# A change to a kernel

A Trainium2 kernel in Tile. Each change is traced through the code before it is run; then its result is given, and at the end why.

## The inputs

From the reference program:

~~~python
D_MODEL = 2048
BATCH = 1
SEQ = 256
DEPTH = 1
CHUNK = 64
D_MIX = D_MODEL
D_CONV = D_MIX // 2
CONV_GROUPS = 16
D_RWKV = D_MIX - D_CONV
RWKV_HEAD = 64
N_RWKV_HEADS = D_RWKV // RWKV_HEAD
CONV_WIDTH = 31
D_DECAY_LORA = 64
D_AAA_LORA = 64
D_GATE_LORA = 160
N_GROUPS = 4
EXPERTS_PER_GROUP = 8
N_EXPERTS = N_GROUPS * EXPERTS_PER_GROUP
TOP_K = 2
D_EXPERT = 512
MOE_BLOCK = 128
RMS_EPS = 1e-6
LN_EPS = 1e-5
GN_EPS = 64e-5
D_IN = 2 * D_CONV + 3 * D_RWKV + D_DECAY_LORA + D_AAA_LORA + D_GATE_LORA
D_SHIFT = D_IN - 2 * D_CONV
kernel_name = 'hybrid_conformer_rwkv7_hmoe_block'
_drawn_inputs = setup_inputs
def setup_inputs(seed: int = 0) -> dict:
    key = jax.random.key(seed)
    ks = jax.random.split(key, 28)
    f32 = jnp.float32
    L = DEPTH
    def nrm(k, shape, scale):
        return jax.random.normal(k, shape, f32) * scale
    return {
        'x': nrm(ks[0], (BATCH, SEQ, D_MODEL), 1.0),
        'norm_mix': 1.0 + nrm(ks[1], (L, D_MODEL), 0.02),
        'w_in': nrm(ks[2], (L, D_MODEL, D_IN), D_MODEL ** -0.5),
        'conv_dw': nrm(ks[3], (L, CONV_WIDTH, D_CONV), CONV_WIDTH ** -0.5),
        'conv_b': nrm(ks[4], (L, D_CONV), 0.02),
        'conv_ln_g': 1.0 + nrm(ks[5], (L, D_CONV), 0.02),
        'conv_ln_b': nrm(ks[6], (L, D_CONV), 0.02),
        'shift_mu': jax.random.uniform(ks[7], (L, D_SHIFT), f32),
        'w0': -1.0 + nrm(ks[8], (L, D_RWKV), 0.5),
        'w_lora_up': nrm(ks[9], (L, D_DECAY_LORA, D_RWKV), 0.1 * D_DECAY_LORA ** -0.5),
        'a0': nrm(ks[10], (L, D_RWKV), 0.5),
        'a_lora_up': nrm(ks[11], (L, D_AAA_LORA, D_RWKV), 0.1 * D_AAA_LORA ** -0.5),
        'g_lora_up': nrm(ks[12], (L, D_GATE_LORA, D_RWKV), D_GATE_LORA ** -0.5),
        'k_k': 0.85 + nrm(ks[13], (L, D_RWKV), 0.05),
        'k_a': 1.0 + nrm(ks[14], (L, D_RWKV), 0.05),
        'r_k': nrm(ks[15], (L, N_RWKV_HEADS, RWKV_HEAD), 0.1),
        'gn_g': 1.0 + nrm(ks[16], (L, D_RWKV), 0.02),
        'gn_b': nrm(ks[17], (L, D_RWKV), 0.02),
        'w_out': nrm(ks[18], (L, D_MIX, D_MODEL), D_MIX ** -0.5),
        'norm_ffn': 1.0 + nrm(ks[19], (L, D_MODEL), 0.02),
        'router_group_w': nrm(ks[20], (L, D_MODEL, N_GROUPS), D_MODEL ** -0.5),
        'router_group_b': nrm(ks[21], (L, N_GROUPS), 0.01),
        'router_expert_w': nrm(ks[22], (L, D_MODEL, N_EXPERTS), D_MODEL ** -0.5),
        'router_expert_b': nrm(ks[23], (L, N_EXPERTS), 0.01),
        'expert_w_gate': nrm(ks[24], (L, N_EXPERTS, D_MODEL, D_EXPERT), D_MODEL ** -0.5),
        'expert_w_up': nrm(ks[25], (L, N_EXPERTS, D_MODEL, D_EXPERT), D_MODEL ** -0.5),
        'expert_w_down': nrm(ks[26], (L, N_EXPERTS, D_EXPERT, D_MODEL), D_EXPERT ** -0.5),
        'norm_final': 1.0 + nrm(ks[27], (D_MODEL,), 0.02),
    }
def setup_inputs(seed=0):
    import zlib
    import numpy as np
    out = dict(_drawn_inputs(seed))
    spreads = {}
    factors = {'conv_ln_b': 2.809,
     'w_lora_up': 5.41,
     'k_k': 10.438,
     'gn_g': 3.181,
     'gn_b': 7.865,
     'router_group_b': 21.486,
     'router_expert_b': 12.391,
     'norm_final': 7.984,
     'conv_b': 2.779,
     'conv_ln_g': 3.537,
     'norm_ffn': 3.079}
    for name, (base, spread) in spreads.items():
        noise = np.random.default_rng([zlib.crc32(name.encode()), seed]).standard_normal(out[name].shape)
        drawn = base * np.exp(spread * noise) if base else spread * noise
        out[name] = __import__('jax').numpy.asarray(drawn.astype(out[name].dtype))
    for name, factor in factors.items():
        out[name] = (out[name] * factor).astype(out[name].dtype)
    return out
~~~

## The kernel

This version passes the check below. Parts that the changes do not touch are left out, as marked.

~~~python
import math
import numpy as np
import concourse.bass as bass
import concourse.tile as tile
import concourse.bacc as bacc
from concourse import mybir
from concourse.bass_utils import run_bass_kernel_spmd
F32 = mybir.dt.float32
F32R = mybir.dt.float32r
F16 = mybir.dt.float16
BF16 = mybir.dt.bfloat16
U8 = mybir.dt.uint8
I32 = mybir.dt.int32
AF = mybir.ActivationFunctionType
OP = mybir.AluOpType
AX = mybir.AxisListType
PSUM = bass.MemoryType.PSUM
D = 2048
T = 256
DC = 1024
NE = 32
CW = 31
LAM = math.exp(-0.5)
CEN = 0.5 * 128 * LAM
O_R, O_K, O_V, O_L = 2 * DC, 3 * DC, 4 * DC, 5 * DC
CAP = 64
NORM = -400
TAPS = -2500
LOW = -1500
GATHER = -24
STARTS = (0, 4, 1, 2, 5, 3, 6)
LORA = ((0, 6), (6, 5), (11, 5))
PSTART = ("l0", "l1", "l2", "l3", "s0", "s1", "s2", "s3", "l4", "l5", "b", *(f"l{k}" for k in range(6, 16)))
TOKENS = ((0, 4), (4, 4), (8, 4), (12, 2), (14, 2))
WSLOT = {4: "ylb", 5: "yla", 6: 0, 7: 1}
RING = 1024
NA, NB, ND, NEX = 6, 6, 3, 1
NXE = 3
CHAIN = 400
QUARTERS = [(512 * i, 512) for i in range(4)]
LAST = QUARTERS[:3] + [(1536, 256), (1792, 256)]
FINAL = [(i, slice(a, b)) for i in range(2) for a, b in ((0, 512), (512, 1024), (1024, 2048))]
def ORDER(A, B, C, D, E):
    return C[0:3] + B + A[0:2] + C[3:] + D + A[2:4] + E + A[4:]
BIG = 65536.0
PC = ["mu_r", "mu_k", "mu_v", "w0", "a0", "k_k", "k_a", "r_k", "gn_g", "gn_b",
      "conv_b", "ln_g", "ln_b"]
PCI = {n: i for i, n in enumerate(PC)}
INPUTS = ["xT", "w_in", "w_out", "pc", "dw", "mul", "nmix", "nffn_c", "wa_up", "g_up1", "g_up2",
          "rw", "rb", "nffn_p", "nfin", "w_lo", "w_outr", "w_gate", "w_up", "w_down"]
def bcast_rows(ap, n):
    return bass.AP(tensor=ap.tensor, offset=ap.offset, ap=[[0, 128], [1, n]])
class Parts:
    def __init__(self, tiles, n):
        self.tiles, self.n = tiles, n
    def __getitem__(self, k):
        n = self.n
        if isinstance(k, slice):
            return self.tiles[k.start // n][:, k.start % n:(k.stop - 1) % n + 1]
        return self.tiles[k // n][:, k % n]
class Block:
    def __init__(self, tc, ins, out, taps=None):
        self.tc = tc
        self.nc = tc.nc
        self.__dict__.update(ins)
        self.out = out
        self.taps = taps or {}
    def tap(self, name, ap):
        if name in self.taps:
            self.nc.gpsimd.dma_start(self.taps[name], ap)
    def first_consts(self):
        nc, P = self.nc, self.cst
        V = nc.vector
        self.ones = self.fcst.tile([128, 128], F32, name="ones")
        V.memset(self.ones, 1.0)
        self.ident = P.tile([128, 128], F32, name="ident")
        V.memset(self.ident, 1.0)
        nc.gpsimd.affine_select(self.ident, self.ident, pattern=[[-1, 128]], compare_op=OP.is_equal, fill=0.0,
                                base=0, channel_multiplier=1)
        col = P.tile([128, 5], F32, name="ccol")
# ... lines 81 to 83 left out
        self.nmix_s = self.fcst.tile([128, 16], F32, name="nmix_s")
        nc.scalar.dma_start(self.nmix_s, self.nmix)
    def const_tiles(self):
        nc, P = self.nc, self.cst
        V, G = nc.vector, nc.gpsimd
        t = lambda shape, dt, name: self.fcst.tile(shape, dt, name=name)
        scr = self.ypool.tile([128, D], F32, tag="mix", name="scr")
        used = 0
        def ts(shape, dt, name):
            nonlocal used
            n = math.prod(shape[1:])
            v = scr[:, used:used + n]
            used += n
            v = v if dt == F32 else v.bitcast(dt)
            return v if len(shape) == 2 else v.rearrange("p (a b) -> p a b", a=shape[1])
        def select(out, pattern, base, cm, op):
            G.affine_select(out, out, pattern=pattern, compare_op=op, fill=0.0, base=base,
                            channel_multiplier=cm)
        ident = self.ident
        self.blk = t([128, 128], F32, "blk")
        blkm = ts([128, 128], F32, "blkm")
# ... lines 105 to 110 left out
        self.cent = t([128, 128], F32, "cent")
        V.tensor_sub(self.cent, ident, blkm)
        f = ts([128, 4, 128], F32, "mkf")
        V.memset(f, 1.0)
        for i in range(4):
            select(f[:, i], [[1, 128]], 0, -1, OP.is_gt if i % 2 == 0 else OP.is_ge)
        self.mkP = t([128, 4, 128], U8, "mkP")
        V.tensor_copy(self.mkP, f)
# ... lines 119 to 127 left out
        G.iota(pp, pattern=[[0, 1]], base=0, channel_multiplier=1)
        V.tensor_tensor(jj2, jj, pp.to_broadcast([128, 128]), op=OP.bitwise_xor)
        xl = ts([128, 128], F32, "xl")
        V.tensor_mul(xl, jj2, low)
# ... lines 132 to 134 left out
        V.tensor_single_scalar(self.mkB1T, xu, 1.0, op=OP.is_equal)
# ... lines 136 to 142 left out
        self.iota64 = P.tile([128, 64], F32, name="iota64")
# ... lines 144 to 149 left out
    def small_loads(self):
        nc, P = self.nc, self.fcst
        q = nc.gpsimd
        def ld(name, shape, src):
            x = P.tile(shape, F32, name=name)
            self.after(q.dma_start(x, src), self.gate_in)
            return x
        self.mul_s = ld("mul_s", [128, 3], self.mul)
        self.pc_s = ld("pc_s", [128, len(PC), 8], self.pc)
        self.dw_s = ld("dw_s", [128, CW, 8], self.dw)
        self.nffnp_s = self.per.tile([128, 16], F32, name="nffnp_s")
        self.after(q.dma_start(self.nffnp_s, self.nffn_p), self.gate_in)
        self.rw_s = ld("rw_s", [128, 16, 36], self.rw)
        self.nffnc_s = ld("nffnc_s", [128, 16], self.nffn_c)
        self.rb_s = ld("rb_s", [128, 36], bcast_rows(self.rb, 36))
        V = nc.vector
        self.omul = P.tile([128, 3], F32, name="omul")
        V.tensor_scalar(self.omul, self.mul_s, -1.0, 1.0, op0=OP.mult, op1=OP.add)
        self.omu = P.tile([128, 3, 8], F32, name="omu")
        V.tensor_scalar(self.omu, self.pc_s[:, 0:3], -1.0, 1.0, op0=OP.mult, op1=OP.add)
        self.hw0 = P.tile([128, 2, 8], F32, name="hw0")
        V.tensor_scalar(self.hw0, self.pc_s[:, PCI["w0"]:PCI["a0"] + 1], 0.5, None, op0=OP.mult)
        V.tensor_scalar(self.dw_s, self.dw_s, 0.5, None, op0=OP.mult)
        self.hka = P.tile([128, 2, 8], F32, name="hka")
        V.tensor_scalar(self.hka[:, 0], self.pc_s[:, PCI["k_a"]], 0.5, None, op0=OP.mult)
        V.tensor_scalar(self.hka[:, 1], self.pc_s[:, PCI["k_a"]], -0.5, 1.0, op0=OP.mult, op1=OP.add)
        self.hgn = P.tile([128, 8], F32, name="hgn")
        V.tensor_scalar(self.hgn, self.pc_s[:, PCI["gn_g"]], -0.5, None, op0=OP.mult)
        self.hln = P.tile([128, 2, 8], F32, name="hln")
        V.tensor_scalar(self.hln, self.pc_s[:, PCI["ln_g"]:PCI["ln_b"] + 1], 0.5, None, op0=OP.mult)
    def after(self, inst, other, sync=True):
        kind = mybir.DependencyClass.Sync if sync else mybir.DependencyClass.NoSync
        self.tc.add_manual_dep(inst.ins, other.ins.name,
                               mybir.DependencyInfo(kind, mybir.DependencyReason.DATA), reason="order")
    def xt(self, k):
        return self.xT_s[k // 8][:, k % 8]
    def pcol(self, name, p):
        return self.pc_s[:, PCI[name], p:p + 1]
    def mm(self, *a, **k):
        self.nc.tensor.matmul(*a, **k)
    def bank(self, pool, shape, tag, **k):
        n = 1
        for s in shape[1:]:
            n *= s
        b = pool.tile([128, 512], F32, tag=tag, name=tag)
        v = b[:, 0:n]
        if len(shape) == 3:
            v = v.rearrange("p (a b) -> p a b", a=shape[1])
        return v
    def chunk(self, src, slot=None):
        n, w = src.shape[1:]
        if isinstance(slot, int):
            c = self.wlast[:, slot]
        else:
            pool, tag = (self.ypool, slot) if slot else (self.ring, "w")
            c = pool.tile([128, 2048], F32, tag=tag, name="w")
        v = c[:, 0:n * w].rearrange("p (a b) -> p a b", a=n)
        self.nc.sync.dma_start(v, src)
        return v
    def split(self, view):
        nc = self.nc
        hi = self.spl.tile([128, 4, 256], F32R, tag="hi", name="hi")
        lo = self.spl.tile([128, 4, 256], F32R, tag="lo", name="lo")
        hi, lo = (t[:, 0:view.shape[1], 0:view.shape[2]] for t in (hi, lo))
        nc.scalar.activation(hi, view, AF.Copy)
        nc.vector.tensor_sub(lo, view, hi.bitcast(F32))
        return hi, lo
    def proj(self, rows, k0, nk, xh, xl, x0, slot=None):
        cols = (0, 128)
        accs = [self.bank(self.pacc, [128, 256], "acc") for _ in cols]
        for b in range(0, nk, 8):
            nb = min(8, nk - b)
            with self.tc.high_priority(offset=2000):
                c = self.chunk(rows[:, k0 + b:k0 + b + nb], slot)
            for g in range(0, nb, 4):
                ng = min(4, nb - g)
                with self.tc.high_priority(offset=2000):
                    hi, lo = self.split(c[:, g:g + ng, :])
                for ci, cc in enumerate(cols):
# ... lines 229 to 236 left out
    def norm_in(self):
        nc = self.nc
        V, A = nc.vector, nc.scalar
        warm = self.tmp.tile([128, 1], F32, tag="t", name="warm")
        A.activation(warm, self.c_rms, AF.Sqrt)
        x = lambda k, n: self.xT_s[k // 8][:, k % 8:k % 8 + n]
        wl = []
        for step in STARTS:
            if step < 4:
                nc.sync.dma_start(x(4 * step, 4), self.xT[step])
            else:
                k, n = LORA[step - 4]
                c = self.chunk(self.w_lo[:, k:k + n])
                wl += [c[:, j] for j in range(n)]
        xn = [self.rwkv_parts(i, F32, "y") for i in range(2)]
        ss = self.bank(self.pmm, [128, 2], "mm")
        la = [self.bank(self.pacc, [128, 288], "acc") for _ in range(2)]
        sqs = []
        for g in range(4):
            for k in range(4 * g, 4 * g + 4):
                V.tensor_scalar(xn[k // 8][k % 8], self.xt(k), self.nmix_s[:, k:k + 1], None, op0=OP.mult)
            sq = self.spl.tile([128, 4, 256], F32, tag="hi" if g % 2 else "lo", name="nsq")
            A.activation(sq, x(4 * g, 4), AF.Square)
            V.tensor_add(sq[:, 0:2], sq[:, 0:2], sq[:, 2:4])
            V.tensor_add(sq[:, 0], sq[:, 0], sq[:, 1])
            sqs.append(sq)
        rs = self.lo.tile([128, 2], F32, name="rs")
        dg = self.tmp.tile([128, 2, 128], F32, tag="t", name="dg")
        rstd = self.bank(self.pmm, [128, 256], "mm")
        last = None
        def ordered(*a, **k):
            nonlocal last
            m = nc.tensor.matmul(*a, **k)
            if last is not None:
                self.after(m, last, sync=False)
            last = m
        for step in PSTART:
            n = int(step[1:] or 0)
            for i in range(2):
                ts = slice(128 * i, 128 * i + 128)
                if step[0] == "l":
                    ordered(la[i], xn[n // 8][n % 8][:, ts], wl[n], start=n == 0, stop=n == 15)
                elif step[0] == "s":
                    ordered(ss[:, i:i + 1], sqs[n][:, 0, ts], self.ones[:, 0:1],
                            start=n + i == 0, stop=n + i == 4)
                else:
                    if i == 0:
                        A.activation(rs, ss, AF.Sqrt, bias=self.c_rms, scale=1.0 / D)
                        self.gate_in = V.reciprocal(rs, rs)
                    V.tensor_scalar(dg[:, i], self.ident, rs[:, i:i + 1], None, op0=OP.mult)
                    ordered(rstd[:, ts], self.ones, dg[:, i], start=True, stop=True)
        yh, yl = (Parts([self.ypool.tile([128, 8, 256], F32R, tag=n + h, name=n + h) for h in "ab"], 8)
                  for n in ("yh", "yl"))
        for g in range(8):
            s = slice(2 * g, 2 * g + 2)
            y = xn[g // 4][2 * (g % 4):2 * (g % 4) + 2]
            V.tensor_mul(y, y, rstd[:, None, :].to_broadcast([128, 2, 256]))
            A.activation(yh[s], y, AF.Copy)
            self.gate_y = V.tensor_sub(yl[s], y, yh[s].bitcast(F32))
        self.yh, self.yl = yh, yl
        self.la, self.rs = la, rs
    def rwkv_parts(self, i, dt, name):
        return Parts([self.mp.tile([128, n, 256], dt, tag=f"m{i}{h}", name=f"{name}{i}{h}")
                      for h, n in (("a", 6), ("b", 2))], 6)
    def w_in_cols(self, c0):
        return self.proj(self.w_in[c0 // 256], 0, 16, self.yh, self.yl, 0)
    def shift(self, ps, mu, omu, out):
        nc = self.nc
        nc.scalar.activation(out, ps, AF.Copy, scale=omu)
        nc.vector.scalar_tensor_tensor(out[:, 1:256], ps[:, 0:255], mu, out[:, 1:256],
                                       op0=OP.mult, op1=OP.add)
    def tt(self, name, shape=(128, 256), dt=F32):
        return self.tmp.tile(list(shape), dt, tag="t", name=name)
    def lg(self, name, shape=(128, 256), dt=F32, bufs=2):
        return self.tmp.tile(list(shape), dt, tag=name, name=name, bufs=bufs)
    def lora(self):
        nc = self.nc
        ps = [self.bank(self.pmm, [128, 256], "mm") for _ in range(3)]
        for i in range(2):
            lt = self.mix[:, 2 * i:2 * i + 2].rearrange("p a b -> p (a b)")[:, 0:288]
            nc.scalar.activation(lt, self.la[i], AF.Copy, scale=self.rs[:, i:i + 1])
            for p, c in zip(ps, (0, 128, 160)):
                nc.tensor.transpose(p[:, 128 * i:128 * i + 128], lt[:, c:c + 128], self.ident)
        T1 = self.lo.tile([128, 256], F32, name="T1")
        G1 = self.lo.tile([128, 256], F32, name="G1")
        G2 = self.lo.tile([128, 256], F32, name="G2")
        for i, (p, t) in enumerate(zip(ps, (T1, G1, G2))):
            self.shift(p, self.mul_s[:, i:i + 1], self.omul[:, i:i + 1], t)
        nc.scalar.activation(T1[0:64], T1[0:64], AF.Tanh)
        for t in (G1, G2):
            nc.scalar.activation(t, t, AF.Tanh, scale=0.5)
            nc.vector.tensor_scalar(t, t, 0.5, 0.5, op0=OP.mult, op1=OP.add)
        self.T1, self.G1, self.G2 = T1, G1, G2
        self.tap("T1", T1)
    def rwkv_decay(self, p):
        nc = self.nc
        V, A = nc.vector, nc.scalar
# ... lines 334 to 341 left out
        sw = self.tt("sw")
        A.activation(sw, zw, AF.Tanh, bias=self.hw0[:, 0, p:p + 1], scale=0.5)
        av = self.lg("av")
        A.activation(av, za, AF.Tanh, bias=self.hw0[:, 1, p:p + 1], scale=0.5)
        c = self.tt("c")
        for j in range(2):
# ... lines 348 to 351 left out
        A.activation(Ph[:, :, 1:129], c.rearrange("p (a b) -> p a b", a=2), AF.Exp, bias=self.c_cen,
                     scale=-0.5 * LAM)
        ncen = self.ncen
        Pi = self.tt("Pi")
        A.activation(Pi, c, AF.Exp, bias=ncen, scale=0.5 * LAM)
        scl = self.lg("scl", (128, 1))
        A.activation(scl, c[:, 127:128], AF.Exp, scale=-0.5 * LAM)
        s.update(p=p, cs=cs, Ph=Ph, Pi=Pi, av=av, scl=scl)
        return s
    def rwkv_k(self, s, kps):
        nc = self.nc
        V, A, p = nc.vector, nc.scalar, s["p"]
# ... lines 364 to 366 left out
        sq = self.tt("sq")
        A.activation(sq, ks, AF.Square, scale=self.pcol("k_k", p))
        ss = self.bank(self.pmm, [128, 256], "mm")
        self.mm(ss, self.blk, sq, start=True, stop=True)
# ... lines 371 to 379 left out
        AR = self.lg("AR", (128, 2, 2, 128))
# ... lines 381 to 383 left out
        V.scalar_tensor_tensor(bt, av, 1.0, kk, op0=OP.add, op1=OP.mult)
        V.scalar_tensor_tensor(bt, bt, -0.25, Pi, op0=OP.mult, op1=OP.mult)
        A.activation(av, av, AF.Identity, scale=self.hka[:, 0, p:p + 1], bias=self.hka[:, 1, p:p + 1])
        V.tensor_mul(ks, ks, av)
        kt = self.lg("kt")
# ... lines 389 to 392 left out
        V, p, AR, Ph = nc.vector, s["p"], s["AR"], s["Ph"]
# ... lines 394 to 404 left out
        V, p = self.nc.vector, s["p"]
# ... lines 406 to 416 left out
    def rwkv_mats(self, s):
        nc = self.nc
        V, A = nc.vector, nc.scalar
        MB, DT1 = self.MB[s["p"] % 2], self.DT1[s["p"] % 2]
# ... lines 421 to 433 left out
        at = self.inv.tile([128, 4, 128], F16, tag="at", name="at", bufs=2)
        A.activation(at, MB[:, :, 0:128], AF.Copy)
        s.update(MB=MB, at=at)
# ... lines 437 to 439 left out
        s["D1"] = self.inv.tile([128, 4, 128], F16, tag="dd", name="dd", bufs=3)
# ... lines 441 to 448 left out
    def rwkv_inv(self, s):
        nc = self.nc
        V, A = nc.vector, nc.scalar
        at, MB = s["at"], s["MB"]
        dd, dt = s["D1"], self.DT1[s["p"] % 2]
        b4 = lambda m: m[:, None, :].to_broadcast([128, 4, 128])
        inv = lambda tag, dt_, bufs: self.inv.tile([128, 4, 128], dt_, tag=tag, name=tag, bufs=bufs)
# ... lines 456 to 504 left out
    def own(self, ps, stride):
        t = ps.rearrange("p a b -> p (a b)")
        return bass.AP(tensor=t.tensor, offset=t.offset, ap=[t.ap[0], [stride, 2], [1, 64]])
    def rwkv_out(self, s):
        nc = self.nc
        V, A = nc.vector, nc.scalar
        p = s["p"]
        TT, MB, tl, AR = s["TT"], s["MB"], s["tl"], s["AR"]
# ... lines 513 to 518 left out
        X = self.lg("X", (128, 2, 128))
# ... lines 520 to 522 left out
        for c in range(2):
# ... lines 524 to 530 left out
            U = self.lg("U", (128, 128))
            for h in range(2):
                A.activation(U[:, hs[h]], u[:, h, hs[h]], AF.Copy)
            if c == 0:
                sp = self.bank(self.pmm, [128, 128], "mm")
                self.mm(sp, tl[:, 2], U, start=True, stop=False)
                self.mm(sp, tl[:, 3], tl[:, 0], start=False, stop=True)
                for h in range(2):
                    A.activation(S1[hs[h], hs[h]], sp[hs[h], hs[h]], AF.Copy, scale=s["scl"][hs[h]])
            y = self.bank(self.pmm, [128, 128], "mm")
            if c == 1:
                self.mm(y, S1, AR[:, 1, 1, :], start=True, stop=False)
            for k in range(2):
                for h in range(2):
                    lhs = (U if k == 0 else tl[:, c])[:, hs[h]]
                    o = 128 if k == 0 else 384
                    self.mm(y[hs[h]], lhs, MB[:, 2 * h + c, o:o + 128],
                            start=k == 0 and c == 0, stop=k == 1)
            A.activation(ys[:, 128 * c:128 * c + 128], y, AF.Copy)
        if p == 0:
            self.tap("ys", ys)
# ... lines 552 to 556 left out
        y2 = self.tt("y2")
        A.activation(y2, yc, AF.Square, scale=0.125)
        var = self.bank(self.pmm, [128, 256], "mm")
        self.mm(var, self.blk, y2, start=True, stop=True)
        sd = self.tt("sd")
        A.activation(sd, var, AF.Abs_reciprocal_sqrt, bias=self.c_gn)
        V.tensor_mul(ys, yc, sd)
        A.activation(sd, sd, AF.Square)
        V.scalar_tensor_tensor(sd, var, self.c_gn, sd, op0=OP.add, op1=OP.mult)
        V.scalar_tensor_tensor(ys, sd, -3.0, ys, op0=OP.add, op1=OP.mult)
        A.activation(ys, ys, AF.Identity, scale=self.hgn[:, p:p + 1], bias=self.pcol("gn_b", p))
        V.tensor_add(ys, ys, s["bv"])
        g = self.bank(self.pmm, [128, 256], "mm")
# ... lines 570 to 572 left out
        self.hilo(ys, self.mr[0][p], self.mr[1][p])
        self.tap(f"mix{p}", ys)
    def conv_gate(self, j, gate):
        sg = self.lg("sg")
        self.nc.scalar.activation(sg, gate, AF.Tanh, scale=0.5)
        return sg
    def conv_taps(self, js, vals, sgs):
        V = self.nc.vector
        for j, val, sg in zip(js, vals, sgs):
            V.scalar_tensor_tensor(self.UP[j % 2][:, CW - 1:], sg, 1.0, val, op0=OP.add, op1=OP.mult)
        for w in range(CW):
            for j in js:
                c, u, d = self.mix[:, j], self.UP[j % 2][:, w:w + 256], self.dw_s[:, w, j:j + 1]
                if w == 0:
                    self.nc.scalar.activation(c, u, AF.Identity, scale=d, bias=self.pcol("conv_b", j))
                else:
                    V.scalar_tensor_tensor(c, u, d, c, op0=OP.mult, op1=OP.add)
    def conv_norm(self):
        nc = self.nc
        V, A = nc.vector, nc.scalar
        mean = self.bank(self.pcn, [128, 256], "cn")
        for j in range(8):
            self.mm(mean, self.ones, self.mix[:, j], start=j == 0, stop=j == 7)
        var = self.bank(self.pcn, [128, 256], "cn")
        for j in range(8):
            V.scalar_tensor_tensor(self.mix[:, j], mean, -1.0 / DC, self.mix[:, j], op0=OP.mult, op1=OP.add)
            d2 = self.lg("sg")
            A.activation(d2, self.mix[:, j], AF.Square)
            self.mm(var, self.ones, d2, start=j == 0, stop=j == 7)
        rstd = self.ypool.tile([128, 256], F32, tag="yha", name="lnr")
        A.activation(rstd, var, AF.Sqrt, bias=self.c_ln, scale=1.0 / DC)
        V.reciprocal(rstd, rstd)
        for j in range(8):
            c = self.mix[:, j]
            V.tensor_mul(c, c, rstd)
            sg = self.lg("sg")
            A.activation(sg, c, AF.Tanh, scale=self.hln[:, 0, j:j + 1], bias=self.hln[:, 1, j:j + 1])
            A.activation(c, c, AF.Identity, scale=self.hln[:, 0, j:j + 1], bias=self.hln[:, 1, j:j + 1])
            V.scalar_tensor_tensor(c, sg, 1.0, c, op0=OP.add, op1=OP.mult)
    def hilo(self, src, hi, lo):
        self.nc.scalar.activation(hi, src, AF.Copy)
        self.nc.vector.tensor_sub(lo, src, hi.bitcast(F32))
    def start(self):
        tc = self.tc
        with tc.high_priority(offset=100000):
            self.first_consts()
            self.norm_in()
        self.rwkv_tiles()
        with tc.issue_after(self.gate_y.ins):
            self.small_loads()
        self.const_tiles()
    def rwkv_tiles(self):
        G = self.nc.gpsimd
        st = self.inv
        self.MB = [st.tile([128, 4, 512], F32, name=f"MB{i}", bufs=1) for i in range(2)]
        self.S1 = [st.tile([128, 128], F32, name=f"S1{i}", bufs=1) for i in range(2)]
        self.UP = [st.tile([128, CW - 1 + 256], F32, name=f"UP{i}", bufs=1) for i in range(2)]
        self.EP = {b: st.tile([128, 4, 128], F16, name=f"EP{b}", bufs=1) for b in (2, 4, 8, 16, 32, 64)}
        self.id16 = st.tile([128, 1, 128], F16, name="id16", bufs=1)
        self.DT1 = [st.tile([128, 4, 128], F16, name=f"DT1{i}", bufs=1) for i in range(2)]
        for i in range(2):
            G.memset(self.MB[i], 0.0)
            G.memset(self.S1[i], 0.0)
            G.memset(self.UP[i][:, 0:CW - 1], 0.0)
    def front(self):
        tc, nc = self.tc, self.nc
        self.mix = self.ypool.tile([128, 8, 256], F32, tag="mix", name="mix")
        self.mr = [self.rwkv_parts(i, F32R, "mr") for i in range(2)]
        V = nc.vector
        V.tensor_copy(self.id16[:, 0], self.ident)
        for i in range(2):
            V.tensor_scalar(self.MB[i][:, :, 0:128], self.ident[:, None, :].to_broadcast([128, 4, 128]), -1.0, None,
                            op0=OP.mult)
        for e in [*self.DT1, *self.EP.values()]:
            nc.scalar.activation(e, self.ident[:, None, :].to_broadcast([128, 4, 128]), AF.Copy)
        self.lora()
        for step in ("c0", "r0", "c1", "r1", "c2", "r2", "c3", "n", "r3"):
            d = int(step[1:] or 0)
            if step[0] == "r":
                self.rwkv_duo(d)
            elif step[0] == "c":
                self.conv_duo(d)
            else:
                with tc.high_priority(offset=NORM):
                    self.conv_norm()
        for kt in range(16):
            nc.gpsimd.tensor_scalar(self.rw_s[:, kt], self.rw_s[:, kt], self.nffnc_s[:, kt:kt + 1], None,
                                    op0=OP.mult)
    def mix_out(self):
        m = self.ap.tile([128, 2, 8, 256], F32R, tag="vt", name="m")
        self.mh, self.ml = ([m[:, i, j] for j in range(8)] for i in range(2))
        self.w_out_pass(8, 6, *self.mr, 0)
        for j in range(8):
            self.hilo(self.mix[:, j], self.mh[j], self.ml[j])
        self.tap("mix", self.mix)
        self.w_out_pass(0, 8, self.mh, self.ml, 0, WSLOT)
        with self.tc.high_priority(offset=2000):
            self.load_rest()
    def rwkv_duo(self, d):
# ... lines 672 to 679 left out
        for i in range(2):
            self.rwkv_v(ss[i], ps[i])
        with self.tc.high_priority(offset=CHAIN):
            for s in ss:
                self.rwkv_mats(s)
# ... lines 685 to 688 left out
    def conv_duo(self, d):
        ps = self.w_in_cols(DC + 256 * d)
        sg = [self.conv_gate(2 * d + i, ps[i]) for i in range(2)]
        ps = self.w_in_cols(256 * d)
        with self.tc.high_priority(offset=TAPS):
            self.conv_taps((2 * d, 2 * d + 1), ps, sg)
    def w_out_pass(self, k0, nk, xh, xl, x0, slots={}):
        for b in range(8):
            ps = self.proj(self.w_out[b], k0, nk, xh, xl, x0, slots.get(b))
            for i in range(2):
                h = self.xt(2 * b + i)
                self.nc.vector.tensor_add(h, h, ps[i])
    def load_rest(self):
        self.wrest = []
        for k in range(2):
            c = self.ring.tile([128, 2048], F32, tag="w", name="w")
            self.nc.sync.dma_start(c, self.w_outr[128 * k:128 * k + 128])
            self.wrest.append(c)
    def rest_block(self, b):
        accs = [self.bank(self.pacc, [128, 256], "acc") for _ in range(2)]
        cs = slice(256 * b, 256 * b + 256)
        hi, lo = (t[:, b % 3] for t in self.wsp)
        with self.tc.high_priority(offset=2000):
            for k in range(2):
                self.nc.scalar.activation(hi[:, k], self.wrest[k][:, cs], AF.Copy)
                self.nc.vector.tensor_sub(lo[:, k], self.wrest[k][:, cs], hi[:, k].bitcast(F32))
        for i in range(2):
            c = slice(128 * i, 128 * i + 128)
            for k in range(2):
                for w, x in ((hi, 0), (hi, 1), (lo, 0)):
                    self.mm(accs[i], w[:, k, c], self.mr[x][6 + k], start=k == 0 and w is hi and x == 0,
                            stop=k == 1 and w is lo)
        return accs
    def w_out_rest(self):
        nc = self.nc
        V, A = nc.vector, nc.scalar
        self.wsp = [self.mp.tile([128, 3, 2, 256], F32R, tag=t, name=t) for t in ("m0a", "m1a")]
        self.acc = self.ap.tile([128, 2, D], F32, tag="acc", name="acc")
        self.vt = self.ap.tile([128, 2, 16, 128], F32, tag="vt", name="vt")
        self.lt = self.bank(self.pcn, [128, 2, 36], "cn")
        self.sqs = self.per.tile([128, 2, len(TOKENS)], F32, name="sqs")
        self.rstd = self.per.tile([128, 2], F32, name="rstd")
        def stats(b):
            for i in range(2):
                ts = slice(128 * i, 128 * i + 128)
                for n in (2 * b, 2 * b + 1):
                    self.mm(self.lt[:, i], self.xt(n)[:, ts], self.rw_s[:, n], start=n == 0 and i == 0,
                            stop=n == 15 and i == 1)
        for b in range(8):
            ps = self.rest_block(b)
            with self.tc.high_priority(offset=500):
                for i in range(2):
                    h = self.xt(2 * b + i)
                    V.tensor_add(h, h, ps[i])
            if b == 3:
# ... lines 744 to 767 left out
    def route(self):
        nc = self.nc
        V, A = nc.vector, nc.scalar
        rt = lambda name, shape, dt=F32, tag=None: self.rt.tile([128] + shape, dt, name=name, tag=tag or name)
        rstd = self.rstd
        V.tensor_reduce(rstd, self.sqs, axis=AX.X, op=OP.add)
        A.activation(rstd, rstd, AF.Sqrt, bias=self.c_rms, scale=1.0 / D)
        V.reciprocal(rstd, rstd)
        L = rt("L", [2, 36])
# ... lines 777 to 812 left out
        pos = self.per.tile([128, 2, 32], F32, name="pos")
# ... lines 814 to 818 left out
    def route_weights(self, pg):
        nc = self.nc
        V, A = nc.vector, nc.scalar
        rt = lambda name, shape, dt=F32, tag=None: self.rt.tile([128] + shape, dt, name=name, tag=tag or name)
# ... lines 823 to 827 left out
        V.tensor_reduce(ps, pe, axis=AX.X, op=OP.add)
# ... lines 829 to 833 left out
        V.tensor_scalar(dn, e2, 1.0, None, op0=OP.add)
# ... lines 835 to 837 left out
        W = self.per.tile([128, 2, 4, 8], F32, name="W")
# ... lines 839 to 850 left out
        self.ovf = self.per.tile([1, 1], F32, name="ovf")
        V.tensor_reduce(self.ovf, mt[0:1, :], axis=AX.X, op=OP.max)
        self.ovi = self.per.tile([1, 1], I32, name="ovi")
        V.tensor_copy(self.ovi, self.ovf)
    def slot_map(self, wk, cols, scale, tag="S"):
        S = wk.tile([128, 2, 128], F32, tag=tag, name="S", bufs=2 if tag == "hid" else None)
        for i in range(2):
            for j in range(2):
                c = cols[j]
                self.mapped = self.nc.vector.tensor_scalar(S[:, i, 64 * j:64 * j + 64], self.iota64, self.pos[:, i, c:c + 1],
                                                           scale(i, c), op0=OP.is_equal, op1=OP.mult)
        return S
    def token_map(self, wk, cols):
        return self.slot_map(wk, cols, lambda i, c: self.rstd[:, i:i + 1])
    def gate_map(self, wk, pg, cols):
        V = self.nc.vector
        S = self.slot_map(wk, cols, lambda i, c: self.W[:, i, c:c + 1], "hid")
        ps = self.bank(pg, [128, 2, 128], "gt")
        for i in range(2):
            self.nc.tensor.transpose(ps[:, i], S[:, i], self.ident)
        flat = ps.rearrange("p a b -> p (a b)")
        gate = wk.tile([128, 1], F32, tag="gate", name="gate", bufs=2)
        V.tensor_reduce(gate, flat, axis=AX.X, op=OP.add)
        ST = wk.tile([128, 2, 128], F32R, tag="ST", name="ST")
        V.tensor_single_scalar(ST.rearrange("p a b -> p (a b)"), flat, 0.0, op=OP.is_gt)
        return gate, ST
    def gather(self, wk, pg, S, g, n=4):
        xe = wk.tile([128, 4, 128], F32, tag="xe", name="xe", bufs=NXE)
        for a in range(0, 4, n):
            k0 = 4 * g + a
            ps = self.bank(pg, [128, n, 128], "gt")
            for j in range(n):
                for i in range(2):
                    self.mm(ps[:, j], self.vt[:, i, k0 + j, :], S[:, i], start=i == 0, stop=i == 1)
            self.nc.vector.tensor_mul(xe[:, a:a + n], ps,
                                      self.nffnp_s[:, k0:k0 + n, None].to_broadcast([128, n, 128]))
        return xe
    def pair(self, wk, pg, py, pgu, load, cols, xe, S, nxt=None, mid=None, late=(), **down):
        gu = self.up_banks(pgu)
        nx = []
        for g in range(4):
            if g >= len(xe):
                xe.append(self.gather(wk, pg, S, g))
            self.expert_up(gu, xe[g], load, g)
            if g == 0:
                for f in late:
                    f()
                if len(xe) == 3:
                    xe.append(self.gather(wk, pg, S, 3))
        if mid is not None:
            mid()
        gate, ST = self.gate_map(wk, pg, cols)
        if nxt is not None:
            S = self.token_map(wk, nxt)
            nx.append(self.gather(wk, pg, S, 0))
        hT = self.hidden(wk, pg, *gu)
        def more(g):
            if nxt is not None:
                nx.append(self.gather(wk, pg, S, g))
        more(1)
        hT = hT()
        more(2)
        late = self.expert_down(wk, py, hT, gate, ST, load, **down)
        return nx, S, late
    def up_banks(self, pgu):
        return self.bank(pgu, [128, 512], "g"), self.bank(pgu, [128, 512], "u")
    def expert_up(self, gu, xe, load, g):
        for which, ps in enumerate(gu):
            cs = [load(which, j, g) for j in range(2)]
            for a in range(4):
                for j in range(2):
                    js = slice(64 * j, 64 * j + 64)
                    self.mm(ps[js], xe[:, a, js], cs[j][:, a, :], start=g + a == 0, stop=g + a == 6)
    def hidden(self, wk, pg, gp, up):
        nc = self.nc
        V, A = nc.vector, nc.scalar
        sg = wk.tile([128, 512], F32, tag="s", name="sg")
        A.activation(sg, gp, AF.Silu)
        hids = []
        for f in range(0, 4, 2):
            hid = wk.tile([128, 2, 128], F32, tag="hid", name="hid", bufs=2)
            V.tensor_mul(hid, *(t.rearrange("s (p f) -> s f p", f=4)[:, f:f + 2] for t in (sg, up)))
            hids.append(hid)
        def rest():
            ps = self.bank(pg, [128, 4, 128], "gt")
            for f in range(4):
                nc.tensor.transpose(ps[:, f], hids[f // 2][:, f % 2], self.ident)
            hT = wk.tile([128, 4, 128], F32, tag="s", name="hT")
            A.activation(hT, ps, AF.Copy)
            return hT
        return rest
    def expert_down(self, wk, py, hT, gate, ST, load, pieces=QUARTERS, after=None, behind=1):
        nc = self.nc
        V, A = nc.vector, nc.scalar
        if after is not None:
            A.activation(self.fs1[:, 0:1], hT[:, 0, 0:1], AF.Sqrt, bias=self.c_rms, scale=0.0)
        todo = []
        def combine(c0, w, yh, yl):
            for i in range(2):
                cb = self.bank(py, [128, w], "cb")
                self.mm(cb, ST[:, i], yh, start=True, stop=False)
                self.mm(cb, ST[:, i], yl, start=False, stop=True)
                a = self.acc[:, i, c0:c0 + w]
                V.tensor_add(a, a, cb)
            if after is not None:
                after(c0, w)
        for c0, w in pieces:
# ... lines 958 to 963 left out
            yh = wk.tile([128, 512], F32R, tag="yh", name="yh", bufs=2)[:, 0:w]
            yl = wk.tile([128, 512], F32R, tag="yl", name="yl")[:, 0:w]
            A.activation(yh, yp, AF.Copy, scale=gate)
            V.scalar_tensor_tensor(yl, yp, gate, yh.bitcast(F32), op0=OP.mult, op1=OP.subtract)
            todo.append(lambda a=(c0, w, yh, yl): combine(*a))
            if len(todo) > behind:
                todo.pop(0)()
        return todo
    def wsrc(self, which, e, q):
        if which < 2:
            w = (self.w_gate, self.w_up)[which][e]
            return w.rearrange("(p a) f -> p a f", a=16)[:, 4 * q:4 * q + 4, :]
        c0, n = q
        return self.w_down[e, c0 // 512][:, :, c0 % 512:c0 % 512 + n]
    def expert_chunk(self, rings, which, e, q):
        r = rings[self.nchunk % len(rings)]
        self.nchunk += 1
        return self.fetch(r[0].tile([128, 2048], F32, tag=r[1], name="w"), which, e, q)
    def fetch(self, c, which, e, q):
        src = self.wsrc(which, e, q)
        v = c[:, 0:4 * src.shape[2]].rearrange("p (a b) -> p a b", a=4)
        self.nc.sync.dma_start(v, src)
        return v
    def final_tiles(self):
        nfb, *self.fin = (self.ring.tile([128, D], F32, tag="w", name=n) for n in ("nfb", "fin0", "fin1"))
        self.nfr = self.fin[0][0:1, :]
        self.nc.gpsimd.dma_start(self.nfr, self.nfin)
        self.one_row = self.fin[1][0:1, 0:128]
        self.nc.vector.memset(self.one_row, 1.0)
        self.nfb = nfb
        self.fs1 = self.per.tile([128, 2], F32, name="fs1")
        self.fss = self.per.tile([128, 2, len(LAST)], F32, name="fss")
    def final_gain(self, pg):
        for c0, w in QUARTERS:
            ps = self.bank(pg, [128, w], "gt")
            self.mm(ps, self.one_row, self.nfr[:, c0:c0 + w], start=True, stop=True)
            self.nc.scalar.activation(self.nfb[:, c0:c0 + w], ps, AF.Copy)
    def final_part(self, c0, w):
        k = [c for c, _ in LAST].index(c0)
        cs = slice(c0, c0 + w)
        for i in range(2):
            self.nc.scalar.activation(self.fin[i][:, cs], self.acc[:, i, cs], AF.Square,
                                      accum_out=self.fss[:, i, k:k + 1])
            self.nc.vector.tensor_mul(self.fin[i][:, cs], self.acc[:, i, cs], self.nfb[:, cs])
    def final_norm(self):
        V, A = self.nc.vector, self.nc.scalar
        s1 = self.fs1
        V.tensor_reduce(s1, self.fss, axis=AX.X, op=OP.add)
        A.activation(s1, s1, AF.Sqrt, bias=self.c_rms, scale=1.0 / D)
        V.reciprocal(s1, s1)
        for i, c in FINAL:
            o = self.fin[i][:, c]
            V.tensor_scalar(o, o, s1[:, i:i + 1], None, op0=OP.mult)
            self.nc.sync.dma_start(self.out[128 * i:128 * i + 128, c], o)
    def overflow(self):
        tc, nc = self.tc, self.nc
        V = nc.vector
        rv = nc.values_load(self.ovi[0:1, 0:1], min_val=0, max_val=255)
        with tc.If(rv >= CAP):
            with tc.tile_pool(name="ov", bufs=1) as wk, \
                    tc.tile_pool(name="ovg", bufs=1, space=PSUM) as pg, \
                    tc.tile_pool(name="ovy", bufs=1, space=PSUM) as py:
                V.tensor_scalar(self.pos, self.pos, -float(CAP), None, op0=OP.add)
                with tc.For_i(0, T // CAP - 1, 1):
                    with tc.For_i(0, NE // 2, 1) as pr:
                        def load(which, j, q):
                            c = wk.tile([128, 2048], F32, tag="ow", name="ow", bufs=4)
                            return self.fetch(c, which, pr * 2 + j, q)
                        S = self.token_map(wk, (0, 1))
                        xe = [self.gather(wk, pg, S, g) for g in range(2)]
# ... lines 1034 to 1036 left out
                        for t in (self.pos, self.W):
                            r = wk.tile([128, 2, 32], F32, tag="rot", name="rot")
# ... lines 1039 to 1045 left out
    def run(self):
        tc, nc = self.tc, self.nc
        from contextlib import ExitStack
        P = lambda name, bufs, side="left", **k: tc.tile_pool(name=name, bufs=bufs, side=side,
                                                              reuse_waits="tile", **k)
        with ExitStack() as top:
            E = top.enter_context
            self.cst = E(P("cst", 1))
            self.per = E(P("per", 1))
            self.ring = E(P("ringA", NA))
            self.nchunk = 0
            self.xT_s = [self.ring.tile([128, 8, 256], F32, tag="w", name="xT_s") for _ in range(2)]
            with P("yp", 1, "right") as self.ypool:
                with ExitStack() as fw, ExitStack() as pf:
                    F = fw.enter_context
# ... lines 1061 to 1067 left out
                    with ExitStack() as rk:
                        R = rk.enter_context
                        self.lo = R(P("lo", 1, "right"))
                        self.tmp = R(P("tmp", 8, "right"))
                        self.inv = R(P("inv", 1, "right"))
                        self.start()
# ... lines 1074 to 1076 left out
                    self.wlast = self.ap.tile([128, 2, 2048], F32, tag="acc", name="wlast")
# ... lines 1078 to 1083 left out
                with ExitStack() as ex:
                    X = ex.enter_context
# ... lines 1086 to 1090 left out
                    B = [(rb, f"b{i}") for i in range(NB)]
                    Ds = [(rd, f"d{i}") for i in range(ND)]
                    Es = [(re, f"e{i}") for i in range(NEX)]
                    C = [(self.ypool, n) for n in ("yhb", "yha", "mix", "ylb", "yla")]
                    A = [(self.ring, "w")] * NA
                    rings = ORDER(A, B, C, Ds, Es)
                    S = self.token_map(wk, (0, 1))
                    mapped = self.mapped
                    def weights():
                        with tc.issue_after(mapped.ins):
                            self.route_weights(pg)
                    with tc.manual_schedule(engines={mybir.EngineType.PE}):
                        xe = [self.gather(wk, pg, S, 0, 2)]
                        late = ()
                        for pr in range(NE // 2):
                            load = lambda w, j, q: self.expert_chunk(rings, w, 2 * pr + j, q)
                            last = pr + 1 == NE // 2
                            if last:
                                rings = [r for r in rings if r[0] is not self.ring]
                                self.final_tiles()
                                late = [*late, lambda: self.final_gain(pg)]
                            xe, S, late = self.pair(wk, pg, py, pgu, load, (2 * pr, 2 * pr + 1), xe, S,
                                                    None if last else (2 * pr + 2, 2 * pr + 3),
                                                    None if pr else weights, late,
                                                    **(dict(pieces=LAST, after=self.final_part) if last else {}))
                        for f in late:
                            f()
                    self.final_norm()
            self.overflow()
def pack(inputs):
    g = {k: np.asarray(v) for k, v in inputs.items()}
    f = {}
# ... lines 1123 to 1155 left out
def kernel(**inputs):
    arrays = pack(inputs)
    nc = bacc.Bacc("TRN2", target_bir_lowering=False, num_devices=1, dynamic_dma_scratch_size=RING)
    ins = {n: nc.dram_tensor(f"in_{n}_dram", a.shape, mybir.dt.from_np(a.dtype), kind="ExternalInput").ap()
           for n, a in arrays.items()}
    out = nc.dram_tensor("out_0_dram", (T, D), F32, kind="ExternalOutput").ap()
    with tile.TileContext(nc) as tc:
        Block(tc, ins, out).run()
    nc.compile()
    r = run_bass_kernel_spmd(nc, [{f"in_{n}_dram": a for n, a in arrays.items()}], core_ids=[0])
    return r.results[0]["out_0_dram"].reshape(1, T, D)
~~~

## The check

Each version is built for the chip and then run in the instruction-level simulator with its race detector on. The run must end, and the outputs must be finite and agree with the reference within bounds. A version can fail by a data race, a semaphore race, a deadlock, NaN or inf, wrong values, a read of memory that it has not written, or a refusal by the build. The simulator fills memory that was never written with NaN and refuses most reads of bytes that still belong to an earlier tile. Tile gives a tile its slot at its first write; tiles of one tag take their slots in the order in which the code first writes them, while other ready work may be reordered; a deadlock over slots is found when the kernel is built. The race detector takes semaphore waits and drains, with what follows from them, as order. Queue order serves between TensorE's matmuls and transposes, except in the row-tile case below; on another engine it does not order a compute instruction's write after an earlier compute instruction's read, whatever the distance. It also counts as data races, when nothing orders them, two engines on one PSUM bank and 32-partition quadrant, reads included; two matmuls from different row tiles of one tiling mode into one bank and quadrant; and two Pool instructions in which different Q7 cores both read or both write the same 16 partitions, the cores being counted from each operand's start partition. A wait on an engine's compute instruction covers its earlier compute instructions. Most reads of SBUF or PSUM bytes last written under another tensor's name are refused, padding included.

## Change 1, to the kernel above

~~~diff
--- before.py
+++ after.py
@@ -28,9 +28,9 @@
 TAPS = -2500
 LOW = -1500
 GATHER = -24
-STARTS = (0, 4, 1, 2, 5, 3, 6)
+STARTS = (0, 4, 1, 2, 3, 5, 6)
 LORA = ((0, 6), (6, 5), (11, 5))
-PSTART = ("l0", "l1", "l2", "l3", "s0", "s1", "s2", "s3", "l4", "l5", "b", *(f"l{k}" for k in range(6, 16)))
+PSTART = (*(f"l{k}" for k in range(6)), "s0", "s1", "s2", "s3", "l6", "b", *(f"l{k}" for k in range(7, 16)))
 TOKENS = ((0, 4), (4, 4), (8, 4), (12, 2), (14, 2))
 WSLOT = {4: "ylb", 5: "yla", 6: 0, 7: 1}
 RING = 1024
@@ -253,10 +253,14 @@
         la = [self.bank(self.pacc, [128, 288], "acc") for _ in range(2)]
         sqs = []
         for g in range(4):
-            for k in range(4 * g, 4 * g + 4):
-                V.tensor_scalar(xn[k // 8][k % 8], self.xt(k), self.nmix_s[:, k:k + 1], None, op0=OP.mult)
             sq = self.spl.tile([128, 4, 256], F32, tag="hi" if g % 2 else "lo", name="nsq")
             A.activation(sq, x(4 * g, 4), AF.Square)
+            for k in range(4 * g, 4 * g + 4):
+                o, c = xn[k // 8][k % 8], self.nmix_s[:, k:k + 1]
+                if k % 4 < 2:
+                    V.tensor_scalar(o, self.xt(k), c, None, op0=OP.mult)
+                else:
+                    A.activation(o, self.xt(k), AF.Copy, scale=c)
             V.tensor_add(sq[:, 0:2], sq[:, 0:2], sq[:, 2:4])
             V.tensor_add(sq[:, 0], sq[:, 0], sq[:, 1])
             sqs.append(sq)
@@ -287,11 +291,12 @@
                     ordered(rstd[:, ts], self.ones, dg[:, i], start=True, stop=True)
         yh, yl = (Parts([self.ypool.tile([128, 8, 256], F32R, tag=n + h, name=n + h) for h in "ab"], 8)
                   for n in ("yh", "yl"))
+        tmp = self.ypool.tile([128, 4, 2, 256], F32, tag="mix", name="ytmp")
         for g in range(8):
             s = slice(2 * g, 2 * g + 2)
-            y = xn[g // 4][2 * (g % 4):2 * (g % 4) + 2]
-            V.tensor_mul(y, y, rstd[:, None, :].to_broadcast([128, 2, 256]))
-            A.activation(yh[s], y, AF.Copy)
+            y = tmp[:, g % 4]
+            V.tensor_mul(y, xn[g // 4][2 * (g % 4):2 * (g % 4) + 2], rstd[:, None, :].to_broadcast([128, 2, 256]))
+            self.gate_h = A.activation(yh[s], y, AF.Copy)
             self.gate_y = V.tensor_sub(yl[s], y, yh[s].bitcast(F32))
         self.yh, self.yl = yh, yl
         self.la, self.rs = la, rs
@@ -620,7 +625,7 @@
         self.rwkv_tiles()
         with tc.issue_after(self.gate_y.ins):
             self.small_loads()
-        self.const_tiles()
+            self.const_tiles()
     def rwkv_tiles(self):
         G = self.nc.gpsimd
         st = self.inv
@@ -639,12 +644,13 @@
         self.mix = self.ypool.tile([128, 8, 256], F32, tag="mix", name="mix")
         self.mr = [self.rwkv_parts(i, F32R, "mr") for i in range(2)]
         V = nc.vector
-        V.tensor_copy(self.id16[:, 0], self.ident)
-        for i in range(2):
-            V.tensor_scalar(self.MB[i][:, :, 0:128], self.ident[:, None, :].to_broadcast([128, 4, 128]), -1.0, None,
-                            op0=OP.mult)
-        for e in [*self.DT1, *self.EP.values()]:
-            nc.scalar.activation(e, self.ident[:, None, :].to_broadcast([128, 4, 128]), AF.Copy)
+        with tc.issue_after(self.gate_y.ins), tc.issue_after(self.gate_h.ins):
+            V.tensor_copy(self.id16[:, 0], self.ident)
+            for i in range(2):
+                V.tensor_scalar(self.MB[i][:, :, 0:128], self.ident[:, None, :].to_broadcast([128, 4, 128]), -1.0, None,
+                                op0=OP.mult)
+            for e in [*self.DT1, *self.EP.values()]:
+                nc.scalar.activation(e, self.ident[:, None, :].to_broadcast([128, 4, 128]), AF.Copy)
         self.lora()
         for step in ("c0", "r0", "c1", "r1", "c2", "r2", "c3", "n", "r3"):
             d = int(step[1:] or 0)
@@ -976,16 +982,19 @@
         c0, n = q
         return self.w_down[e, c0 // 512][:, :, c0 % 512:c0 % 512 + n]
     def expert_chunk(self, rings, which, e, q):
-        r = rings[self.nchunk % len(rings)]
+        return self.fetch(self.slot(rings, "w"), which, e, q)
+    def slot(self, rings, name):
+        pool, tag = rings[self.nchunk % len(rings)]
+        assert name == "w" or tag[0] in "bdw"
         self.nchunk += 1
-        return self.fetch(r[0].tile([128, 2048], F32, tag=r[1], name="w"), which, e, q)
+        return pool.tile([128, 2048], F32, tag=tag, name=name)
     def fetch(self, c, which, e, q):
         src = self.wsrc(which, e, q)
         v = c[:, 0:4 * src.shape[2]].rearrange("p (a b) -> p a b", a=4)
         self.nc.sync.dma_start(v, src)
         return v
-    def final_tiles(self):
-        nfb, *self.fin = (self.ring.tile([128, D], F32, tag="w", name=n) for n in ("nfb", "fin0", "fin1"))
+    def final_tiles(self, rings):
+        nfb, *self.fin = (self.slot(rings, n)[:, 0:D] for n in ("nfb", "fin0", "fin1"))
         self.nfr = self.fin[0][0:1, :]
         self.nc.gpsimd.dma_start(self.nfr, self.nfin)
         self.one_row = self.fin[1][0:1, 0:128]
@@ -1106,8 +1115,7 @@
                             load = lambda w, j, q: self.expert_chunk(rings, w, 2 * pr + j, q)
                             last = pr + 1 == NE // 2
                             if last:
-                                rings = [r for r in rings if r[0] is not self.ring]
-                                self.final_tiles()
+                                self.final_tiles(rings)
                                 late = [*late, lambda: self.final_gain(pg)]
                             xe, S, late = self.pair(wk, pg, py, pgu, load, (2 * pr, 2 * pr + 1), xe, S,
                                                     None if last else (2 * pr + 2, 2 * pr + 3),
~~~

### Trace

1. The diff, hunk by hunk.
 - `STARTS`: the third x load now precedes the second `w_lo` chunk. `PSTART`: `s0..s3` follow `l5`, and `l6` precedes `b`.
 - `norm_in` loop: the square is issued first; for k%4 of 2 and 3 the product `xn` moves to ScalarE.
 - `norm_in` tail: a new tile `ytmp`, tag `mix` of `ypool`, 4·2·256·4 = 8192 bytes; the product goes there instead of in place; `gate_h` is kept.
 - `start`: `const_tiles` goes under `issue_after(gate_y)`.
 - `front`: constant copies go under two nested `issue_after` blocks.
 - `expert_chunk`, `slot`, `final_tiles`: `nfb`, `fin0`, `fin1` take slots from the rotation of rings; the last pair no longer drops `self.ring` from `rings`.

2. `STARTS` = (0,4,1,2,3,5,6). Does `wl` keep its order? Steps 4, 5, 6 still come in that order, giving 6+5+5 = 16 entries. Tag `w` holds two `xT_s` tiles and three chunks, 5 of NA = 6 slots. Nothing waits for a slot.

3. `PSTART`: is any group's flag order disturbed? `ss` starts at n+i = 0 (s0, i=0) and stops at 4 (s3, i=1). Column 1 begins without start after column 0's start cleared the bank's bits, so it overwrites there; the Trainium skill's account of has_written bits permits this with disjoint columns. `la[i]` starts at l0 and stops at l15, with each `la[i]` in its own bank. l0..l15 each occur once: 6 + 1 + 9 = 16.

4. Could the PE chain and the `spl` slots form a cycle? `nsq` uses tags lo, hi, lo, hi. Even with one slot per tag, the square of g=2 waits for the s0 matmuls, behind l5. l5 needs `xn` 5, which VectorE writes in g=1, and `wl[5]` from the first chunk. Neither needs g=2. l6 before `b` needs `xn` 6 (ScalarE, g=1) and the second chunk, which needs no slot release. No cycle.

5. Is the ScalarE product legal? `A.activation(o, self.xt(k), AF.Copy, scale=c)` has a [128,1] SBUF scale; the kernel uses the same form in `lora` with `scale=self.rs[:, i:i + 1]`. Each `xn` plane is written whole before l_k reads it, and semaphores come from Tile's tracking.

6. `ytmp`: planes g%4. At g=0 plane 0 is written; at g=4 plane 0 is rewritten after ScalarE read it into `yh` and VectorE into `yl`; g=7 uses plane 3. Those WAR edges are tracked. The input slice at g=2 is start 4, stop 6 of `xn[0]`, giving `tiles[0][:, 4:6]`; at g=3, start 6, stop 8, giving `tiles[1][:, 0:2]`. Shapes are [128,2,256]. Only `rstd` is in PSUM.

7. Tag `mix` order: `ytmp`, then `scr`, then `mix`. `scr`'s first write needs `ytmp` released, whose last reader is `gate_y`. Does any reader of `ytmp` depend on `const_tiles`? `norm_in` uses `ones`, `ident`, `nmix_s` and the column constants, all from `first_consts`. `const_tiles` VectorE work is placed after `gate_y` as well, in the same direction. Part of `const_tiles` is left out; the printed part shows no back edge.

8. `front`: VectorE copies after `gate_y`, ScalarE copies after `gate_h`. Both targets are traced earlier and depend on nothing in `front`. The printed lines do not show how nested blocks are stacked; nothing indicates that they are refused.

9. Now the rotation. A has 6 entries, B 6, C 5, Ds 3, Es 1: 21. `ORDER` gives index 0-2 yhb, yha, mix; 3-8 b0..b5; 9-10 w; 11-12 ylb, yla; 13-15 d0..d2; 16-17 w; 18 e0; 19-20 w.

10. Value of `nchunk` at the last pair. `expert_up` loads 2 whiches × 2 experts for each of 4 g: 16. The loads in `expert_down` are left out, but `wsrc` for which = 2 gives one expert's 4 × n block per piece, so two experts over `QUARTERS` need 4·2 = 8. That is 24 per pair; 15·24 = 360, and 360 = 17·21 + 3. `overflow` calls `fetch` and does not count. So `final_tiles` takes indices 3, 4, 5: `nfb` = b0, `fin0` = b1, `fin1` = b2. The assertion holds, since tag[0] is "b". `nchunk` becomes 363.

11. Are b0, b1, b2 asked for again in the last pair? `load` still closes over `rings` of length 21. The 16 up chunks take counts 363..378, which are indices 6..20 and then 0. `LAST` has five pieces, 10 chunks: 379, 380 (indices 1, 2) are piece (0,512); 381, 382 (indices 3, 4 = b0, b1) are piece (512,512); 383, 384 (indices 5, 6 = b2, b3) are piece (1024,512). So the second down piece asks for b0, the slot of `nfb`.

12. Could b0 have two slots? The line creating `rb` is left out. NB = 6 distinct tags "b0".."b5" are each entered once in the rotation, as single slots; the six-slot ring instead enters one tag "w" six times. At two each, 48 KiB would be added to six ring, six b, five y, three d and one e chunks of 8 KiB (168 KiB) plus `acc` and `vt` of 16 KiB each, or 200 KiB; that exceeds the about 208 KiB the Trainium skill gives as usable. So one slot per tag.

13. Can `nfb` be released before that chunk's load? `final_part` reads it for every piece: `V.tensor_mul(self.fin[i][:, cs], self.acc[:, i, cs], self.nfb[:, cs])`, called as `after` at the end of `combine`. For (512,512), `combine` needs `yh` and `yl`, made from the down product of chunks 381 and 382. `nfb` is therefore released only after work that needs chunk 381, and chunk 381's DMA needs the release. `fin0` (b1) and `fin1` (b2) are held even later, to the output DMAs. Each closes the same cycle.

14. Does it rest on the exact per-pair count? Three final tiles plus 26 chunks make 29 requests over 21 entries, so requests 22 to 24 always return to the final tiles' entries. Only "w" entries, which share six slots, would escape; at 360 the entries are b. The old code avoided this by dropping `self.ring` and holding its three tiles there; the filter is gone and nothing replaces it.

15. Weighing: the early hunks close. The slot cycle is independent of schedule and follows from the tile order per tag. It should be met at the build as a deadlock over slots, before any simulation.

Verdict before the run: it deadlocks (chance of passing: 5 in 100).

### Result

The version deadlocked.

~~~text
DeadlockException: Deadlock detected!
Tile w_11065 (needed by I-11066, InstDMACopy from kernel.py::994) is waiting for a slot of tag 'b0' of pool 'ringB' (bufs=1); all of that tag's slots are held by nfb_10886.
Tile w_11067 (needed by I-11068, InstDMACopy from kernel.py::994) is waiting for a slot of tag 'b1' of pool 'ringB' (bufs=1); all of that tag's slots are held by fin0_10887.
Tile w_11094 (needed by I-11095, InstDMACopy from kernel.py::994) is waiting for a slot of tag 'b2' of pool 'ringB' (bufs=1); all of that tag's slots are held by fin1_10888.
If the tiles on a line above must be live at the same time, raise bufs= for their tag or give some of them another tag.
  line 1170, in kernel: with tile.TileContext(nc) as tc:
~~~

## Trying a fix

Steps 11 and 13 found it: w_11065, w_11067 and w_11094 want 'b0', 'b1' and 'b2' of 'ringB' (bufs=1), held by nfb_10886, fin0_10887 and fin1_10888. The repair must drop those three entries before the last pair's loads, as the removed filter dropped the ring it used.

~~~diff
--- before.py
+++ after.py
@@ -1116,5 +1116,7 @@
                             last = pr + 1 == NE // 2
                             if last:
+                                held = [rings[(self.nchunk + k) % len(rings)] for k in range(3)]
                                 self.final_tiles(rings)
+                                rings = [r for r in rings if r not in held]
                                 late = [*late, lambda: self.final_gain(pg)]
                             xe, S, late = self.pair(wk, pg, py, pgu, load, (2 * pr, 2 * pr + 1), xe, S,
~~~

With b0 to b2 gone, 18 entries remain. The count is 363 = 20·18 + 3, so the next chunk takes b3 and the rotation goes on unbroken; the 26 chunks return only to slots of earlier chunks. No new space is taken. The risks are a fault in the early hunks that the deadlock hid, and a left-out overflow part that may read the final tiles after their pool closes; the assertion on `bdw` suggests that this was considered. Chance of passing: 85 in 100.

The patched version passed the check.

The run confirms that the slots no longer form a cycle and that the whole change, nested `issue_after` blocks included, passes the check; the patched version was not run on a chip. No early hunk was tested alone. The patch cures the fault, adds no explicit dependency and leaves the final tiles in slots taken from the rotation. The forecast's remark on the left-out overflow part was a guess; the pass shows no fault there, but the printed text does not show whether the run entered the block under `tc.If(rv >= CAP)`.

## Why change 1 failed

Tiles of one tag take its slots in the order of the code. A tile must therefore not share a single-slot tag with a later tile that its own last uses wait for. The rule comes from Tile's slot order, so no schedule avoids the cycle. Before the change, the final tiles took `self.ring` slots, and the filter removed those entries from the rotation.

On a chip. The build stops while the instructions are being ordered, so no program exists and nothing reaches a chip.

The trace in hindsight. Steps 9 to 13 decided it, and the message bears them out. It settles the doubt of step 12, which had inferred one slot per tag from a space estimate because the line creating `rb` is left out. Step 10 inferred the down loads from `wsrc`, and the tags in the message fit that count.

Step 1 miscounts one load: the x load that now precedes the second `w_lo` chunk is the fourth, index 3, not the third. The deadlock does not turn on it.

Step 14 stands: by the message the entries b0 to b2 have one slot each and cannot escape, and the space estimate of step 12 says the same of the other b entries and, at 24 KiB more, of the d entries, whose pool is left out; the e and `ypool` entries are barred to the final tiles by the new assertion, and only "w" has further slots. No three neighbouring entries of the rotation are all "w", so the final tiles could not have taken "w" slots alone.

Step 8 left nested `issue_after` open; the patched version passes with it.

To carry over. When long-lived tiles are taken from a rotation of single-slot tags, count the requests that follow while those tiles live. Where a request returns to a held slot and the last use of the tile there waits for that request, the entry must leave the rotation, or its tag needs another slot, or one of the two tiles another tag.
